# A change to a kernel

A Trainium2 kernel in raw Bass. Each change is traced through the code before it is run; then its result is given, and at the end why.

## The inputs

From the reference program:

~~~python
D_MODEL = 1024
BATCH = 1
SEQ = 512
DEPTH = 2
HEAD_DIM = 64
N_RET = 6
N_NSA = 6
N_KV = 2
HPG = N_NSA // N_KV
N_GM = 4
GM_DIM = 64
RET_W = N_RET * HEAD_DIM
NSA_W = N_NSA * HEAD_DIM
GM_W = N_GM * GM_DIM
MIX_W = RET_W + NSA_W + GM_W
RET_CHUNK = 128
CMP_LEN = 32
CMP_STRIDE = 16
SEL_BLOCK = 64
N_SEL = 16
WINDOW = 512
Q_BLOCK = 128
GM_CHUNK = 128
N_BUCKETS = 32
MAX_DISTANCE = 128
ROPE_THETA = 10000.0
D_FF = -(-8 * D_MODEL // (3 * 256)) * 256
SPLIT_SIZES = (RET_W, RET_W, RET_W, RET_W, NSA_W, 3 * 2 * N_KV * HEAD_DIM, 3 * N_NSA, 2 * GM_W)
IN_W = sum(SPLIT_SIZES)
EPS = 1e-6
BIG = 1e9
NEG = -1e30
GRID_W = 64
CTX_LEN = 256
N_MIXERS = 2
N_DN_LAYERS = (DEPTH + N_MIXERS - 1) // N_MIXERS
N_DA_LAYERS = DEPTH // N_MIXERS
DN_HEADS = 8
DN_DK = 128
DN_DV = 128
DN_CONV = 5
DN_CHUNK = 64
DA_HEADS = 8
DA_DIM = 64
DA_QBLOCK = 128
ROPE_BASE = 10000.0
FFN_HIDDEN = -(-(8 * D_MODEL) // (3 * 256)) * 256
DEEPNORM_ALPHA = (2.0 * DEPTH) ** 0.25
LN_EPS = 1e-5
def setup_inputs(seed=0):
    out = dict(first_inputs(seed))
    for name, value in second_inputs(seed + 1).items():
        if name != "x":
            out[name + "_2"] = value
    return out
def setup_inputs(seed=0):
    import zlib
    import numpy as np
    out = dict(_drawn_inputs(seed))
    spreads = {}
    factors = {'nsa_q_gain': 8.0,
     'nsa_k_gain': 8.0,
     'gm_b': 6.254,
     'ffn_norm': 2.891,
     'ada_b_2': 6.155,
     'dn_norm_g_2': 31.318,
     'da_lambda_2': 4.493,
     'da_subln_g_2': 30.404,
     'rel_bias': 2.91}
    for name, (base, spread) in spreads.items():
        noise = np.random.default_rng([zlib.crc32(name.encode()), seed]).standard_normal(out[name].shape)
        drawn = base * np.exp(spread * noise) if base else spread * noise
        out[name] = jnp.asarray(drawn.astype(out[name].dtype))
    for name, factor in factors.items():
        out[name] = (out[name] * factor).astype(out[name].dtype)
    return out
~~~

## The kernel

This version passes the check below. Parts that the changes do not touch are left out, as marked.

~~~python
import math
import numpy as np
import concourse.bass as bass
from concourse import mybir
from concourse.alu_op_type import AluOpType as ALU
F32 = mybir.dt.float32
F32R = mybir.dt.float32r
ACT = mybir.ActivationFunctionType
AX = mybir.AxisListType
P = 128
EPS = 1e-6
D = 1024
# ... lines 13 to 41 left out
                  ("w2k", 256), ("w2v", 64), ("ws", 512), ("gm_b", 4)):
    SM[_name] = (_at, _n)
    _at += _n
N_SM = _at
C1 = {}
_at = 0
for _name, _n in (("decay", 3072), ("cos", 512), ("sin", 512), ("causal", 128),
                  ("blk", 128), ("flip", 128), ("valid", 1)):
    C1[_name] = (_at, _n)
    _at += _n
N_C1 = _at
def table(*parts):
    out, at = {}, 0
    for name, n in parts:
        out[name] = (at, n)
        at += n
    return out, at
C2, N_C2 = table(("tri", 256), ("gmask", 256), ("imask", 256), ("b16", 64), ("corner16", 64), ("eye", 64), ("zero_eye", 64), ("norm_g", 128),
                  ("ln", 48))
DN, N_DN = table(("conv", 60), ("alog", 8), ("dt", 8))
N_WAB = 2 * 16
C3, N_C3 = table(("subln_column", 1))
C0 = {"ident": (0, 128), "ones": (128, 128)}
N_C0 = 256
def t5_bucket(dist):
    n = np.maximum(dist, 0)
    nf = np.maximum(n, 1).astype(np.float32)
    large = 16 + (np.log(nf / np.float32(16)) / np.float32(math.log(8)) * np.float32(16)).astype(np.int32)
    return np.where(n < 16, n, np.minimum(large, 31))
class Arena:
    def __init__(self, tensor, start, end):
        self.tensor, self.at, self.end = tensor, start, end
    def take(self, *shape):
        n = int(np.prod(shape))
        start, self.at = self.at, self.at + n
        assert self.at <= self.end, (self.at, self.end)
        v = self.tensor[:, start:start + n]
        if len(shape) == 2:
            v = v.rearrange("p (a b) -> p a b", b=shape[1])
        elif len(shape) == 3:
            v = v.rearrange("p (a b c) -> p a b c", b=shape[1], c=shape[2])
        return v
class Chained:
    def __init__(self, eng, sem):
        self.eng, self.sem, self.n = eng, sem, 0
    def link(self, instruction):
        self.n += 1
        instruction.then_inc(self.sem, 1)
        self.eng.wait_ge(self.sem, self.n)
def cols(table, tile, name, *shape):
    at, n = table[name]
    v = tile[:, at:at + n]
    if len(shape) == 2:
        v = v.rearrange("p (a b) -> p a b", b=shape[1])
    return v
class Semaphores:
    def __init__(self, nc):
        sem = nc.alloc_semaphore
        self.sv_taken = sem("sv_taken")
        self.st_ps = sem("st_ps")
        self.vstd_ready = sem("vstd_ready")
        self.ov_summed = sem("ov_summed")
        self.osq_ready = sem("osq_ready")
        self.kn_ps = sem("kn_ps")
        self.vms_ready = sem("vms_ready")
        self.values_ready = sem("values_ready")
        self.hid_ps = sem("hid_ps")
        self.sv_ps = sem("sv_ps")
        self.kcv_ps = sem("kcv_ps")
        self.kn_std = sem("kn_std")
        self.kc_sq = sem("kc_sq")
        self.pt_ready_dve = sem("pt_ready_dve")
        self.v_ready = sem("v_ready")
        self.hid_ready = sem("hid_ready")
        self.st_ready = sem("st_ready")
        self.s_ready = sem("s_ready")
        self.ov_weighted = sem("ov_weighted")
        self.heads_ps = sem("heads_ps")
        self.heads_mixed = sem("heads_mixed")
        self.kb_ready = sem("kb_ready")
# ... lines 122 to 127 stand in the diff
        self.pt_ps = sem("pt_ps")
        self.o_ps = sem("o_ps")
        self.combined_pool = sem("combined_pool")
        self.heads_copied = sem("heads_copied")
        self.mods_loaded = sem("mods_loaded")
        self.ov_ps = sem("ov_ps")
        self.ab_ps = sem("ab_ps")
        self.mods_ready = sem("mods_ready")
        self.ab_done = sem("ab_done")
        self.softplus_ready = sem("softplus_ready")
        self.prefix_ready = sem("prefix_ready")
        self.prefix_turned = sem("prefix_turned")
        self.convolved = sem("convolved")
        self.decay_ps = sem("decay_ps")
        self.neg_abs_ready = sem("neg_abs_ready")
        self.exps_ready = sem("exps_ready")
        self.pt_ready = sem("pt_ready")
        self.lam_exps_ready = sem("lam_exps_ready")
        self.lam_loaded = sem("lam_loaded")
        self.log_decay_ready = sem("log_decay_ready")
        self.qkv_silu = sem("qkv_silu")
        self.lam_sums_ready = sem("lam_sums_ready")
        self.nstd_ready = sem("nstd_ready")
        self.tok_taken = sem("tok_taken")
        self.sq_ready = sem("sq_ready")
        self.stat_done = sem("stat_done")
        self.combined = sem("combined")
        self.tok_done = sem("tok_done")
        self.head_normed = sem("head_normed")
        self.swap_landed = [sem(f"swap_landed{i}") for i in range(4)]
        self.head_sq_ready = sem("head_sq_ready")
        self.head_ms_ready = sem("head_ms_ready")
        self.gate_rows_loaded = sem("gate_rows_loaded")
        self.head_sq_summed = sem("head_sq_summed")
        self.head_std_ready = sem("head_std_ready")
        self.padding_ready = sem("padding_ready")
        self.pool_events = sem("pool_events")
        self.pe_events = sem("pe_events")
        self.act_events = sem("act_events")
        self.dve_events = sem("dve_events")
        self.loaded = sem("loaded")
        self.pe_chain = sem("pe_chain")
        self.dve_chain = sem("dve_chain")
        self.pool_chain = sem("pool_chain")
        self.act_chain = sem("act_chain")
        self.arrived = sem("arrived")
        self.mm_taken = sem("mm_taken")
        self.lo_ready = sem("lo_ready")
        self.piece_used = sem("piece_used")
        self.mm_done = sem("mm_done")
        self.x_hi_ready = sem("x_hi_ready")
        self.hs_ready = sem("hs_ready")
        self.tr_done = sem("tr_done")
        self.tr_taken_act = sem("tr_taken_act")
        self.x_lo_ready = sem("x_lo_ready")
        self.x_added = sem("x_added")
        self.stats_ready = sem("stats_ready")
        self.var_ready = sem("var_ready")
        self.dev_ready = sem("dev_ready")
        self.centred = sem("centred")
        self.head_scaled = sem("head_scaled")
        self.x_normed = sem("x_normed")
        self.centred_dve = sem("centred_dve")
        self.rows_loaded = sem("rows_loaded")
        self.silu_ready = sem("silu_ready")
        self.hid_taken = sem("hid_taken")
        self.gate_ps = sem("gate_ps")
        self.hs_used = sem("hs_used")
        self.last_inverse = sem("last_inverse")
        self.last_scaled = sem("last_scaled")
        self.last_shifted = sem("last_shifted")
        self.hs_hi_ready = sem("hs_hi_ready")
        self.std_ready = sem("std_ready")
        self.cond_ready = sem("cond_ready")
        self.ostd_ready = sem("ostd_ready")
        self.meansq_ready = sem("meansq_ready")
        self.squares_ready = sem("squares_ready")
        self.cond_padded = sem("cond_padded")
        self.cond_loaded = sem("cond_loaded")
        self.ng_turned = sem("ng_turned")
# ... lines 208 to 231 left out
        self.used_in = {
# ... lines 233 to 245 left out
            "da": span(self.p_ready, self.arrived),
# ... lines 247 to 269 left out
    S = Semaphores(nc)
    k.S = S
# ... lines 272 to 287 left out
    k.psum = nc.alloc_psum_tensor("psum", [P, 8, 512], F32)
    k.ps = k.psum[:, :, :]
# ... lines 290 to 297 left out
    tiles = Arena(xt_operands, 0, 2 * KT * SEQ).take(16, SEQ)
# ... lines 299 to 329 left out
    k.both = lambda nt: (k.xTh, k.xTl) if nt > NT1 else (k.x1h, k.x1l)
# ... lines 331 to 459 left out
    for _ in range(n):
# ... lines 461 to 467 left out
    dve, S = e.eng, k.S
# ... lines 469 to 508 left out
def no_pool(k, e, _=None):
    pass
def setup_act(k, e):
    act, S, T = e.eng, k.S, k.T
# ... lines 513 to 529 left out
    dve, S = e.eng, k.S
# ... lines 531 to 541 left out
    S = k.S
# ... lines 543 to 547 left out
    S = k.S
# ... lines 549 to 552 left out
    S = k.S
# ... lines 554 to 556 left out
    S = k.S
# ... lines 558 to 564 left out
    S = k.S
# ... lines 566 to 571 left out
    for i, (at, n) in enumerate(((0, 512), (512, 384))):
        last = pe.matmul(k.ps[:, flip_bank(h) + i, 0:n], flip, k.hankel[:, h, at:at + n], start=True, stop=True)
    last.then_inc(S.flip_ps, 1)
def flips_dve(k, dve, h):
    S = k.S
# ... lines 577 to 581 left out
        at = 415 - P * i
        ins = dve.tensor_copy(k.biasc[:, h, i, 0:N_CMP], flipped[:, at:at + 16 * (N_CMP - 1) + 1:16])
    ins.then_inc(S.flip_taken, 1)
class Turn:
# ... lines 586 to 591 left out
    def each(self):
        return [(n, kt, t0, slice(t0 * P, (t0 + m) * P)) for n, (kt, t0, m) in enumerate(self.jobs)]
class TurnPe:
    def __init__(self, k, pe, src, turn, released, source=None, made=None, made_from=0):
        self.k, self.pe, self.src, self.turn, self.released, self.n = k, pe, src, turn, released, 0
# ... lines 597 to 617 left out
def turn_scaled_act(k, e, dst, turn, scale=None, before={}):
    act, S = e.eng, k.S
# ... lines 620 to 625 left out
def turn_scaled_dve(k, e, dst, turn, scale=None, halfway=None, before={}):
    dve, S = e.eng, k.S
# ... lines 628 to 639 left out
def turn_shifted_act(k, e, dst, turn, scale, shift, before={}):
    act, S = e.eng, k.S
# ... lines 642 to 647 left out
def turn_shifted_dve(k, e, dst, turn, before={}):
    dve, S = e.eng, k.S
    def rest(n):
        _, kt, t0, span = turn.each()[n]
# ... lines 652 to 665 left out
    act, S = e.eng, k.S
# ... lines 667 to 676 left out
    dve, S = e.eng, k.S
# ... lines 678 to 684 left out
    act, S = e.eng, k.S
# ... lines 686 to 691 left out
def rms_dve(k, e, name, turn, before={}):
    dve, S = e.eng, k.S
# ... lines 694 to 697 left out
def in_t_pe(k, e, slot):
    pe, S = e.eng, k.S
# ... lines 700 to 704 left out
    turn = TurnPe(k, pe, k.hn, IN_TURN, S.x_lo_ready)
    turn.upto(4)
    for g in range(13):
# ... lines 708 to 720 left out
        for kt in range(KT):
# ... lines 722 to 728 left out
            last = product3(k, pe, k.ps[:, g % 4, :], pair(w, slice(at, at + P)), pair((k.x1h, k.x1l), kt),
# ... lines 730 to 735 left out
        at = NG_AT + 2 * NG * kt
# ... lines 737 to 745 left out
        last = pe.transpose(k.ps[:, 5, 2 * NG * t:2 * NG * (t + 1)], k.tmp[0:2 * NG, t * P:(t + 1) * P],
                            k.ident[0:2 * NG, 0:2 * NG])
    last.then_inc(k.S.ng_turned, 1)
def pair(v, *index):
    return tuple(part[(slice(None),) + index] for part in v)
def in_t_act(k, e, _):
    act, S = e.eng, k.S
# ... lines 753 to 772 left out
    dve, S = e.eng, k.S
# ... lines 774 to 808 left out
def in_tok_pe(k, e, slot):
    pe, S = e.eng, k.S
# ... lines 811 to 816 left out
    for c in range(3):
        for part in range(2):
            w = take_split(k, pe, slot, 2 * c + part)
            for t in range(NT1):
# ... lines 821 to 825 left out
                for i in range(4 if n >= NT1 or part else 0):
                    last = product3(k, pe, k.ps[:, 4 + t, :], pair((k.x1h, k.x1l), 4 * part + i, slice(t * P, (t + 1) * P)),
                                    pair(w, slice(512 * i, 512 * i + 512)), part == 0 and i == 0, part == 1 and i == 3)
                if part == 1:
                    last.then_inc(S.tok_done, 1)
            if c == 0 and part == 0:
                for i in range(4):
                    quarter_ready(k, pe, i)
                    for t in range(NT1):
                        product3(k, pe, k.ps[:, 4 + t, :], pair((k.x1h, k.x1l), i, slice(t * P, (t + 1) * P)),
                                 pair(w, slice(512 * i, 512 * i + 512)), i == 0, False)
            piece_used(k, slot)
def in_tok_act(k, e, _):
    act, S = e.eng, k.S
# ... lines 840 to 847 left out
    for n in range(12):
# ... lines 849 to 857 left out
        out, ps = k.tok[:, t, c, :], k.ps[:, 4 + n % 4, :]
        if c == 0:
            act.activation(out, ps, ACT.Copy).then_inc(S.tok_taken, 1)
        elif c == 1:
# ... lines 862 to 866 left out
    dve, S = e.eng, k.S
# ... lines 868 to 890 left out
def compress_hidden_pe(k, pe, slot):
    S = k.S
    pe.wait_ge(S.kb_ready, 4)
    for j in range(2):
        w1 = take_raw(k, pe, slot).rearrange("p (l c) -> p l c", c=64)
        for l in range(32):
            a, r = divmod(l, 16)
            for g in range(2):
                rows = slice(64 * g, 64 * g + 64)
                rhs = k.kb[rows, 2 * j + a, :].rearrange("p (n r) -> p n r", r=16)[:, a:a + N_CMP, r]
                last = pe.matmul(k.ps[0:64, 6 + g, 32 * j:32 * j + N_CMP], w1[rows, l, :], rhs,
# ... lines 902 to 907 left out
    S = k.S
# ... lines 909 to 915 left out
    S = k.S
# ... lines 917 to 922 left out
        last = pe.matmul(k.ps[0:N_CMP, 7, 64 + 64 * g:128 + 64 * g], k.hidc[0:64, 2 + g, 0:N_CMP], w2v[0:64, :],
                         start=True, stop=True)
# ... lines 925 to 931 left out
    S = k.S
# ... lines 933 to 947 left out
    S = k.S
# ... lines 949 to 966 left out
    S = k.S
# ... lines 968 to 989 left out
def retention_pe(k, e, slot):
    pe, S = e.eng, k.S
    def scores(p):
        for n, (j, g) in enumerate(RET_SCORES):
            rows = slice(64 * g, 64 * g + 64)
            if p:
                pe.wait_ge(S.st_ready, 8 * (p - 1) + last_in_bank(j, g))
            if p == 1 and j == 2:
                pe.wait_ge(S.sv_taken, 2 * g + 2)
            pe.matmul(ret_scores(k, j, g), k.tt[rows, 3 + p, j * P:(j + 1) * P], k.tt[rows, p, j * P:SEQ],
                      start=True, stop=True).then_inc(S.st_ps, 1)
    def values(p):
# ... lines 1002 to 1004 left out
        elif p == 1:
# ... lines 1006 to 1014 left out
    def turned_back(p):
# ... lines 1016 to 1018 left out
        last.then_inc(S.o_ps, 1)
    scores(0)
# ... lines 1021 to 1025 left out
    scores(1)
    turned_back(0)
    values(1)
    scores(2)
# ... lines 1030 to 1034 left out
def retention_act(k, e, _):
    act, S = e.eng, k.S
    compress_act(k, act)
    act.activation(k.small[:, 254:255], k.eps, ACT.Exp)
    for p in range(RET_PAIRS):
        act.wait_ge(S.heads_ps, p + 1)
        act.activation(k.ret_turned(p), k.ps[:, ret_bank(p), :], ACT.Copy).then_inc(S.heads_copied, 1)
        act.wait_ge(S.o_ps, p + 1)
# ... lines 1043 to 1045 left out
    dve, S = e.eng, k.S
# ... lines 1047 to 1091 left out
def nsa_pe(k, e, slot, behind_scores):
    pe, S = e.eng, k.S
    def scores(s):
        hp, i, br = PAIRS[s]
        for g in range(2):
            rows = slice(64 * g, 64 * g + 64)
            if s >= 2:
                pe.wait_ge(S.s_ready, 2 * (s - 2) + g + 1)
            keys = k.kc[rows, 0:N_CMP] if br == 0 else k.tt[rows, 10 + br, 0:(i + 1) * P]
            pe.matmul(k.ps[:, 2 * (s % 2) + g, 0:pair_keys(s)], k.tt[rows, 6 + hp, i * P:(i + 1) * P], keys,
                      start=True, stop=True).then_inc(S.s_ps, 1)
    def turn(v):
        nk = pair_keys(v)
        for g in range(2):
            pe.wait_ge(S.p_ready, 2 * v + g + 1)
            if v >= 1:
                pe.wait_ge((S.pt_ready, S.pt_ready_dve)[g], v)
            for j in range(0, nk, P):
                m = min(P, nk - j)
                last = pe.transpose(k.ps[0:m, 4 + g, j:j + P], k.pexp(v, g)[:, j:j + m], k.ident)
            last.then_inc(S.pt_ps, 1)
    def weigh(v):
        hp, i, br = PAIRS[v]
        b = v // 3
        if v % 3 == 0 and b >= 2:
            pe.wait_ge(S.ov_taken, b - 1)
        for g in range(2):
            pe.wait_ge((S.pt_ready, S.pt_ready_dve)[g], v + 1)
            at = VCOLS * (3 * g + br)
            out = k.ps[:, 6 + b % 2, at:at + VCOLS]
            if br == 0:
                last = pe.matmul(out, k.ptr(v, g)[0:N_CMP, 0:P], k.vcs[0:N_CMP, g, :], start=True, stop=True)
            else:
                for j in range(i + 1):
                    last = pe.matmul(out, k.ptr(v, g)[:, j * P:(j + 1) * P], k.vs[:, j, br - 1, g, :],
                                     start=j == 0, stop=j == i)
            last.then_inc(S.ov_ps, 1)
    for j in range(N_PAIRS // 2 + 2):
        turned_too = 1 <= j <= N_PAIRS // 2
        if j < N_PAIRS // 2:
            scores(2 * j)
            scores(2 * j + 1)
# ... lines 1134 to 1137 left out
        if j >= 2:
            weigh(2 * j - 3)
# ... lines 1140 to 1144 left out
        if turned_too:
            weigh(2 * j - 2)
def nsa_act(k, e, _):
    act, S = e.eng, k.S
    for s in range(N_PAIRS + 2):
        if 1 <= s <= N_PAIRS:
            v = s - 1
            nk = pair_keys(v)
            for g in range(2):
# ... lines 1154 to 1156 left out
                act.activation(k.pexp(v, g)[:, 0:nk], k.sneg(v, g)[:, 0:nk], ACT.Exp,
                               bias=k.nmax[:, 2 * v + g:2 * v + g + 1], scale=-1.0).then_inc(S.p_ready, 1)
# ... lines 1159 to 1168 left out
def nsa_dve(k, e, behind_biased):
    dve, S = e.eng, k.S
    def biased(s, g):
        hp, i, br = PAIRS[s]
        nk, h = pair_keys(s), hp + 3 * g
        dve.wait_ge(S.s_ps, 2 * s + g + 1)
        if s >= 2:
            dve.wait_ge(S.p_ready, 2 * (s - 2) + g + 1)
# ... lines 1177 to 1213 left out
def nsa_pool(k, e, _=None):
    pool, S = e.eng, k.S
# ... lines 1216 to 1223 left out
        hp, i, _ = PAIRS[3 * b]
# ... lines 1225 to 1229 left out
def rows_pe(k, e, slot, xT, nt, chunks, turn=None):
    pe, S = e.eng, k.S
    def product(c, part, t, i, w):
        return product3(k, pe, k.ps[:, (c * nt + t) % 8, :], pair(xT, 4 * part + i, slice(t * P, (t + 1) * P)),
                        pair(w, slice(512 * i, 512 * i + 512)), part == 0 and i == 0, part == 1 and i == 3)
# ... lines 1235 to 1263 left out
    turn = TurnPe(k, e.eng, k.mix, ROWS_TURN[NT1], k.S.x_lo_ready, made=k.S.head_scaled, made_from=RET_AT // P)
# ... lines 1265 to 1269 left out
    S = k.S
# ... lines 1271 to 1282 left out
    dve, S = e.eng, k.S
# ... lines 1284 to 1289 left out
def ffn_pe(k, e, slot, xT, hs, nt, between=None, late=None, turn=None):
    pe, S = e.eng, k.S
    def down(w, c, f, t):
# ... lines 1293 to 1300 left out
        last = product3(k, pe, k.ps[:, 4 * (1 - c) + t, :], pair(hs[j % len(hs)], slice(t * P, (t + 1) * P)),
                        pair(w, slice(512 * (f % 4), 512 * (f % 4) + 512)), f == 0, f == FT - 1)
        if f == FT - 1:
            last.then_inc(S.mm_done, 1)
    for f in range(FT):
# ... lines 1306 to 1308 left out
        for half in range(2):
            for kt in range(KT):
# ... lines 1311 to 1315 left out
                last = product3(k, pe, k.ps[:, 2 * (f % 2) + half, 0:nt * P], pair(w, slice(c, c + P)), pair(xT, kt),
# ... lines 1317 to 1339 left out
    for _ in range(2):
        piece_used(k, slot)
def ffn_act(k, e, silu, hid, hs, nt, between=None, late=None):
    act, S = e.eng, k.S
# ... lines 1344 to 1366 left out
    dve, S = e.eng, k.S
# ... lines 1368 to 1414 left out
    S = k.S
    buffer = n % 2 if n < len(ADA_AT) else 0
    before = n - 2 if n < len(ADA_AT) else n - 1
# ... lines 1418 to 1423 left out
    S = k.S
# ... lines 1425 to 1438 left out
    S = k.S
    pe.wait_ge(S.ada_row0, KT * (group + 1))
    pe.wait_ge(S.ada_row1, KT * (group + 1))
    for row in range(2):
# ... lines 1443 to 1447 left out
    S = k.S
# ... lines 1449 to 1452 left out
        last = pe.transpose(k.ps[:, bank, P * blk:P * blk + P], k.ada_out[:, group, P * blk:P * blk + P], k.ident)
    last.then_inc(S.ada_tr, 1)
def ada_take_dve(k, dve, group):
    S = k.S
# ... lines 1457 to 1461 left out
    S = k.S
# ... lines 1463 to 1467 left out
    pe, S = e.eng, k.S
# ... lines 1469 to 1482 left out
    turn = TurnPe(k, pe, k.hn, FFN1_TURN, S.x_lo_ready)
# ... lines 1484 to 1488 left out
    act, S, T = e.eng, k.S, k.T
# ... lines 1490 to 1493 left out
def cond_pool(k, e, _=None):
# ... lines 1495 to 1499 left out
    act, S, T = e.eng, k.S, k.T
# ... lines 1501 to 1553 left out
def place2(k, arena, arena_end, x_mem):
# ... lines 1555 to 1563 left out
    rows = Arena(k.arena_operands, rt_at, rt_at + 1024)
    k.prefix_rows, k.pick = rows.take(512), rows.take(512)[:, 0:2 * NT2]
# ... lines 1566 to 1622 left out
    k.aq = a.take(HEADS, SEQ)
    k.ak = a.take(HEADS, NT2 * P)
# ... lines 1625 to 1645 left out
    turn = TurnPe(k, pe, k.x, FFN_TURN[nt], k.S.tr_taken_act, source)
# ... lines 1647 to 1653 left out
def modt_act(k, e, layer, which, nt, before={}):
    turn_shifted_act(k, e, k.both(nt), FFN_TURN[nt], mod_scale(k, layer, which), mod_shift(k, layer, which), before)
def modt_dve(k, e, nt, before={}):
# ... lines 1657 to 1662 left out
    S = k.S
# ... lines 1664 to 1676 left out
        row = (c // 4) * P + 32 * (c % 4) + n % 2
# ... lines 1678 to 1684 left out
    act, S, T = e.eng, k.S, k.T
# ... lines 1686 to 1693 left out
    modt_act(k, e, 0, 0, NT2, before={4: [constants]})
# ... lines 1695 to 1699 left out
SEGS = ((0, 512, 0), (512, 256, 516))
def qkv_dst(k, n):
    return (k.qT[:, n, :] if n < 4 else k.kT[:, n - 4, :]) if n < 8 else k.vT[n % 4]
def head_columns_pe(k, pe, slot, n, segs, turn=None, between=None):
    S = k.S
# ... lines 1705 to 1708 left out
    for s, (at, m, _) in enumerate(segs):
        for kt in range(KT):
# ... lines 1711 to 1715 left out
            last = product3(k, pe, k.ps[:, 2 * (n % 2) + s, 0:m], pair(k.w, slice(col, col + P)),
                            pair((k.xTh, k.xTl), kt, slice(at, at + m)), kt == 0, kt == KT - 1)
# ... lines 1718 to 1722 left out
def gate_products_pe(k, pe):
    pe.wait_ge(k.S.hs_ready, 1)
    for s, (at, m, _) in enumerate(SEGS):
# ... lines 1726 to 1733 left out
        last = pe.transpose(k.ps[:, 6, 2 * N_WAB * t:2 * N_WAB * (t + 1)], k.ab[0:2 * N_WAB, t * P:(t + 1) * P],
                            k.ident[0:2 * N_WAB, 0:2 * N_WAB])
# ... lines 1736 to 1745 left out
def head_turned_pe(k, pe, v):
    S = k.S
# ... lines 1748 to 1750 left out
    elif v == HALF:
        pe.wait_ge(S.head_ms_ready, 3)
    elif v > HALF:
        pe.wait_ge(S.tr_taken_act, first_turns(k) + v - HALF)
    for t in range(NT2):
        last = pe.transpose(k.ps[:, turn_banks(v)[t // 4], (t % 4) * P:(t % 4) * P + P], qkv_dst(k, v)[:, t * P:(t + 1) * P],
                            k.ident)
    last.then_inc(S.tr_done, 1)
def head_turned_act(k, act, v):
    S = k.S
# ... lines 1761 to 1772 left out
    S = k.S
# ... lines 1774 to 1782 left out
ROW_PARTS = (slice(0, 2 * NT2), slice(64, 64 + 2 * NT2))
# ... lines 1784 to 1800 left out
def qkv_pe(k, e, slot, _):
    pe = e.eng
    turn = modt_turn_pe(k, pe, NT2) if k.half == 0 else None
    for n in range(N_QKV + 2):
        if n == N_QKV:
            pe.wait_ge(k.S.mm_taken, N_QKV - 1)
        if n < N_QKV:
            head_columns_pe(k, pe, slot, n, SEGS, turn)
# ... lines 1809 to 1833 left out
    S = k.S
# ... lines 1835 to 1840 left out
    S = k.S
# ... lines 1842 to 1845 left out
def qkv_act(k, e, _):
    act, S = e.eng, k.S
# ... lines 1848 to 1852 left out
    for n in range(N_QKV + 2):
        if 1 <= n <= N_QKV:
            v = n - 1
            act.wait_ge(S.convolved, v + 1)
            for at, m, to in SEGS:
                last = act.activation(qkv_dst(k, v)[:, at:at + m], k.conv[v % 2][:, to:to + m], ACT.Silu)
            last.then_inc(S.qkv_silu, 1)
        if n < N_QKV:
# ... lines 1861 to 1863 left out
            for s, (at, m, to) in enumerate(SEGS):
# ... lines 1865 to 1888 left out
    S = k.S
# ... lines 1890 to 1898 left out
    S = k.S
# ... lines 1900 to 1905 left out
    S = k.S
# ... lines 1907 to 1910 left out
def norms_folded_dve(k, dve, e):
    S = k.S
# ... lines 1913 to 1916 left out
    for d in range(2):
        half = slice(4 * d, 4 * d + 4)
# ... lines 1919 to 1921 left out
    for d in range(2):
        half = slice(4 * d, 4 * d + 4)
# ... lines 1924 to 1928 left out
    dve, S = e.eng, k.S
# ... lines 1930 to 1938 left out
        for at, end in ((0, 2), (514, 518), (774, 776)):
# ... lines 1940 to 1991 left out
    at = {}
    for engine, ops in ORDERS.items():
        n = 0
        for turn in range(N_STEPS + LAST_BACK):
# ... lines 1996 to 2009 left out
    return tuple((taker, s, of) for taker, of in TAKEN_BOTH[name]) if d == BOTH else ((TAKEN[name], s, d),)
def rings():
    place, last = {}, {}
# ... lines 2013 to 2029 left out
        engine, n = AT[name, s, d]
# ... lines 2031 to 2052 left out
BLOCKS = tuple(slice(32 * n, 32 * n + 32) for n in range(4))
PAIRED = (slice(0, 64), slice(64, P))
def inner(r):
    return slice(r.start % 64, r.start % 64 + 32)
def halves(d):
    return (slice(0, 64), slice(64, P)) if d == 0 else (slice(64, P), slice(0, 64))
# ... lines 2059 to 2062 left out
def scan_pe(k, e, slot, _):
# ... lines 2064 to 2082 left out
    def blocks(out, lhs, rhs, tiles=BLOCKS):
# ... lines 2084 to 2089 left out
    def of(d, name, a=None):
# ... lines 2091 to 2103 left out
        at = 2 * CHUNKS[d][s] + d
# ... lines 2105 to 2161 left out
    def z0(s):
# ... lines 2163 to 2166 left out
        for h in range(HALF):
            for d in range(2):
                for rows, _ in quarters(d):
                    last = pe.matmul(out[rows, h, :], k.buf[d]["wy"][rows, 1, h, :], k.buf[d]["wy"][rows, 0, h, :],
                                     start=True, stop=True)
        st.done(last)
    def y1(s):
# ... lines 2174 to 2177 left out
        for h in range(HALF):
            for d in range(2):
                for rows, others in quarters(d):
                    last = pe.matmul(out[rows, h, :], k.buf[d]["low"][others, h, rows], k.buf[d]["x"][others, h, others],
                                     start=True, stop=True)
        st.done(last)
    def xx1(s):
# ... lines 2185 to 2188 left out
        for h in range(HALF):
            for rows in BLOCKS:
                last = pe.matmul(out[rows, h, :], k.both_buf["z0"][rows, h, :], k.both_buf["y1"][rows, h, :],
                                 start=True, stop=True)
        st.done(last)
    def w2y2(s):
# ... lines 2195 to 2198 left out
        for h in range(HALF):
            for d in range(2):
                rows, others = halves(d)
                x, low = k.buf[d]["x"], k.buf[d]["low"]
                pe.matmul(w[rows, h, :], x[rows, h, rows], k.ident[rows, rows], start=True, stop=True)
                last = pe.matmul(y[rows, h, :], low[others, h, rows], x[others, h, others], start=True, stop=True)
        st.done(last)
    def xx2(s):
# ... lines 2207 to 2210 left out
        for h in range(HALF):
            for rows in PAIRED:
                last = pe.matmul(out[rows, h, :], k.both_buf["w2"][rows, h, :], k.both_buf["y2"][rows, h, :],
# ... lines 2214 to 2231 left out
def scan_act(k, e, _):
# ... lines 2233 to 2267 left out
    def v1c(s, d):
        if runs("v1c", s):
            st.begin("v1c", s, d, (("xx1", BOTH),))
            for rows, others in quarters(d):
                last = act.activation(k.buf[d]["x"][rows, :, others], small(k, "xx1", s, BOTH)[rows, :, :], ACT.Copy)
# ... lines 2273 to 2289 left out
def scan_dve(k, e, _):
# ... lines 2291 to 2336 left out
    def v1c(s, d):
        if runs("v1c", s):
            st.begin("v1c", s, d, (("xx1", BOTH),))
            for rows, others in quarters(d):
                last = dve.tensor_copy(k.buf[d]["x"][rows, :, others], small(k, "xx1", s, BOTH)[rows, :, :])
# ... lines 2342 to 2346 left out
    def v2a(s, d):
        if runs("v2a", s):
            rows, others = halves(d)
            st.begin("v2a", s, d, (("xx2", BOTH),))
            st.done(dve.tensor_copy(k.buf[d]["x"][rows, :, others], middle(k, "xx2", s, BOTH)[rows, :, :]))
# ... lines 2352 to 2414 left out
    act, S = e.eng, k.S
# ... lines 2416 to 2422 left out
    dve, S = e.eng, k.S
# ... lines 2424 to 2442 left out
    act, S, T = e.eng, k.S, k.T
# ... lines 2444 to 2455 left out
    dve, S = e.eng, k.S
# ... lines 2457 to 2467 left out
    turn = TurnPe(k, e.eng, k.mixed[src], ROWS_TURN[nt], k.S.x_lo_ready, made=k.S.head_scaled if src == "a" else None)
# ... lines 2469 to 2481 left out
    before = {q: [first.quarter] for q in range(QUARTERS)}
# ... lines 2483 to 2489 left out
        before = {0: [scaled(0), scaled(1), first.quarter], 1: [scaled(2), first.quarter], 2: [scaled(3), first.quarter],
                  3: [scaled(4), scaled(5), scaled(6), scaled(7), first.quarter]}
# ... lines 2492 to 2499 left out
    dve, S = e.eng, k.S
# ... lines 2501 to 2503 left out
        row = k.gt[:, gate + t // 4, 512 * c:512 * c + 512]
# ... lines 2505 to 2524 left out
    dve, S = e.eng, k.S
# ... lines 2526 to 2532 left out
    act, S = e.eng, k.S
    act.wait_ge(S.var_ready, 1)
    act.activation(k.small[:, 120:120 + nt], k.small[:, 112:112 + nt], ACT.Sqrt).then_inc(S.dev_ready, 1)
def normed_act(k, e, index, nt, rows):
    act, S = e.eng, k.S
# ... lines 2538 to 2540 left out
    act.dma_start(rows, k.T["ln"][index:index + 1].broadcast_to([P, 2, D])).then_inc(S.rows_loaded, 16)
def normed_dve(k, e, nt):
    dve, S = e.eng, k.S
# ... lines 2544 to 2546 left out
def rows_pool(k, e, rows, nt):
    pool, S = e.eng, k.S
    pool.wait_ge(S.rows_loaded, 16)
    for t in range(nt):
        e.link(pool.tensor_tensor(k.x[:, t, :], k.x[:, t, :], rows[:, 0, :], ALU.mult))
        pool.tensor_tensor(k.x[:, t, :], k.x[:, t, :], rows[:, 1, :], ALU.add).then_inc(S.x_normed, 1)
def row_dve(k, dve, rows, t, beta):
    S, x = k.S, k.x[:, t, :]
    if beta:
        dve.wait_ge(S.x_normed, t + 1)
        dve.tensor_tensor(x, x, rows[:, 1, :], ALU.add).then_inc(S.combined, 1)
    else:
        dve.wait_ge(S.rows_loaded, 16)
        dve.tensor_tensor(x, x, rows[:, 0, :], ALU.mult).then_inc(S.x_normed, 1)
def last_act(k, e):
    act, S = e.eng, k.S
# ... lines 2563 to 2576 left out
    pool, S = e.eng, k.S
# ... lines 2578 to 2582 left out
def last_dve(k, e, n):
    dve, S = e.eng, k.S
    c, t = divmod(n, NT1)
    half = slice(512 * c, 512 * c + 512)
# ... lines 2587 to 2610 left out
    ffn_pe(k, e, slot, k.both(NT1), k.hs_ring, NT1, turn=normed_turn_pe(k, e.eng, NT1))
# ... lines 2612 to 2637 left out
def ffn_all_pe(k, e, slot, _):
    pe, S = e.eng, k.S
    xT = k.both(NT2)
    spin_pe(k, pe, k.c2[:, 0:512], 3, 2)
    turn = normed_turn_pe(k, pe, NT2)
    for f in range(FT):
# ... lines 2644 to 2646 left out
        for half in range(2):
            for s, (at, m) in enumerate(ALL_SEGS):
                for kt in range(KT):
# ... lines 2650 to 2654 left out
                    last = product3(k, pe, k.ps[:, 4 * (f % 2) + 2 * half + s, 0:m], pair(w, slice(c, c + P)),
                                    pair(xT, kt, slice(at, at + m)), kt == 0, kt == KT - 1)
        piece_used(k, slot)
        last.then_inc(S.gate_ps, 1)
    def down(w, c, part, i, t):
        f = 4 * part + i
        j = FT * c + f
        n, bank = down_job(c, t)
# ... lines 2663 to 2667 left out
        last = product3(k, pe, k.ps[:, bank, :],
                        pair(hs_whole(k, j), slice(t * P, (t + 1) * P)),
                        pair(w, slice(512 * i, 512 * i + 512)), f == 0, f == FT - 1)
# ... lines 2671 to 2690 left out
    act, S = e.eng, k.S
# ... lines 2692 to 2711 left out
    dve, S = e.eng, k.S
# ... lines 2713 to 2745 left out
def dap_pe(k, e, slot, _):
    pe, S = e.eng, k.S
    spin_pe(k, pe, k.c2[:, 0:512], 3, 2)
    turn = normed_turn_pe(k, pe, NT2)
    for n in range(16):
        head_columns_pe(k, pe, slot, n, SEGS if n >= 8 else SEGS[:1], turn)
# ... lines 2752 to 2755 left out
    for c in range(2):
        for part in range(2):
            w = take_split(k, pe, slot, 8 + 2 * c + part)
            for t in range(NT2):
# ... lines 2760 to 2764 left out
                for i in range(4):
                    last = product3(k, pe, v_bank(k, n),
                                    pair((k.xTh, k.xTl), 4 * part + i, slice(t * P, (t + 1) * P)),
                                    pair(w, slice(512 * i, 512 * i + 512)), part == 0 and i == 0, part == 1 and i == 3)
                if part == 1:
                    last.then_inc(S.tok_done, 1)
            piece_used(k, slot)
    pe.wait_ge(S.tok_taken, 8)
    spin_pe(k, pe, k.c2[:, 0:512], 0, 3)
def da_dst(k, n):
    return k.aq[:, n, :] if n < 8 else k.ak[:, n - 8, :]
def da_swapped(k, n):
    return k.av[:, 4 + n % 4 // 2, 512 * (n % 2):512 * (n % 2) + 512]
def every_other(v, h):
    return v[h:P:2, :]
def dap_act(k, e, _):
    act, S, T = e.eng, k.S, k.T
    normed_act(k, e, 1, NT2, k.lnrow_at[1])
    act.dma_start(k.c3, T["c3"]).then_inc(S.loaded, 16)
    modt_act(k, e, 1, 0, NT2)
    act.dma_start(k.rotary, T["rotary"]).then_inc(S.loaded, 16)
    act.dma_start(k.lamt[:, 0:128].rearrange("p (a b) -> p a b", b=64), T["lam"][0:1].broadcast_to([P, 2, 64])).then_inc(S.lam_loaded, 16)
    act.dma_start(k.rb.rearrange("p (a b) -> p a b", b=64)[:, 0:2, :], T["lam"][1:2].broadcast_to([P, 2, 64])).then_inc(S.lam_loaded, 16)
    for n in range(16):
        if n == 8:
            gate_rows_act(k, e, 1)
        act.wait_ge(S.mm_done, n + 1)
        ins = act.activation(da_dst(k, n)[:, 0:512], k.ps[:, 2 * (n % 2), :], ACT.Copy,
                             scale=-HD ** -0.5 if n < 8 else 1.0)
        if n >= 8:
            ins = act.activation(da_dst(k, n)[:, 512:768], k.ps[:, 2 * (n % 2) + 1, 0:256], ACT.Copy)
        ins.then_inc(S.mm_taken, 1)
        if n >= 4:
            act.wait_ge(S.stat_done, n - 3)
        act.wait_ge(S.mm_taken, n + 1)
        for h in range(2):
            act.dma_start(every_other(da_swapped(k, n), h), every_other(da_dst(k, n)[:, 0:512], 1 - h)).then_inc(S.swap_landed[n % 4], 16)
    act.wait_ge(S.combined, NT1)
    for n in range(2 * NT2):
        c, t = divmod(n, NT2)
        act.wait_ge(S.tok_done, n + 1)
        if n == 4:
            act.wait_ge(S.stat_done, 16)
        act.activation(k.av[:, t, 512 * c:512 * c + 512], v_bank(k, n), ACT.Copy).then_inc(S.tok_taken, 1)
    act.wait_ge(S.lam_sums_ready, 1)
    act.activation(k.lamt[:, 130:132], k.lamt[:, 128:130], ACT.Exp).then_inc(S.lam_exps_ready, 1)
    act.wait_ge(S.gate_rows_loaded, 64)
def dap_dve(k, e, _):
    dve, S = e.eng, k.S
    normed_dve(k, e, NT2)
    first = FirstPiece(k, e)
    modt_dve(k, e, NT2, {**{2 * q: [first.quarter] for q in range(QUARTERS)}, KT + 1: [lambda: split_dve(k, e, 1)]})
    split_dve(k, e, 2)
    dve.wait_ge(S.loaded, 32)
    dve.wait_ge(S.lam_loaded, 32)
    lam = k.lamt[:, 0:128].rearrange("p (a b) -> p a b", b=64)
    e.link(dve.tensor_tensor(lam, lam, k.rb.rearrange("p (a b) -> p a b", b=64)[:, 0:2, :], ALU.mult))
    dve.tensor_reduce(k.lamt[:, 128:130], lam, AX.X, ALU.add).then_inc(S.lam_sums_ready, 1)
    for n in range(16):
        if n % 2 == 0 and n >= 4:
            split_dve(k, e, n // 2 + 1)
        if n >= 8:
            row_dve(k, dve, k.lnrow_at[1], *divmod(n - 8, 2))
        x = da_dst(k, n)[:, 0:512]
        dve.wait_ge(S.swap_landed[n % 4], 32 * (n // 4 + 1))
        if n:
            dve.wait_ge(S.stat_done, n)
        e.link(dve.tensor_tensor(k.ra, x, k.rotary[:, 0, :], ALU.mult))
        e.link(dve.tensor_tensor(da_swapped(k, n), da_swapped(k, n), k.rotary[:, 1, :], ALU.mult))
        dve.tensor_tensor(x, k.ra, da_swapped(k, n), ALU.add).then_inc(S.stat_done, 1)
    for n in range(9, 12):
        split_dve(k, e, n)
    dve.wait_ge(S.lam_exps_ready, 1)
    e.link(dve.tensor_tensor(k.lamt[:, 132:133], k.lamt[:, 131:132], k.lamt[:, 130:131], ALU.subtract))
    e.link(dve.tensor_scalar(k.lamt[:, 133:134], k.lamt[:, 132:133], -LAMBDA_INIT, None, ALU.add))
AUNITS = [(h, i) for h in range(HEADS) for i in range(NT1)]
KEYS = NT2 * P
HALF_KEYS = 384
def da_pe(k, e, slot, _):
    pe, S = e.eng, k.S
    n = len(AUNITS)
# ... lines 2846 to 2861 stand in the diff
            pe.wait_ge(S.combined_pool, v + 1)
        if v or part:
            pe.wait_ge(S.pt_ready, 2 * v + part)
        for j in range(3):
            at = HALF_KEYS * part + j * P
            last = pe.transpose(k.ps[:, 6, j * P:(j + 1) * P], k.ap[v % 3][:, 0, at:at + P], k.ident)
        last.then_inc(S.pt_ps, 1)
    def weigh(v):
        h, i = AUNITS[v]
        pe.wait_ge(S.pt_ready, 2 * v + 2)
        if v:
            pe.wait_ge(S.ov_taken, v)
        for j in range(NT2):
            last = pe.matmul(k.ps[:, 7, 0:P], k.apt[v % 2][:, j * P:(j + 1) * P], k.av[:, j, h * P:(h + 1) * P],
# ... lines 2876 to 2894 stand in the diff
    def turned_half(v, part):
        act.wait_ge(S.pt_ps, 2 * v + part + 1)
        if v >= 2 and part == 0:
            act.wait_ge(S.ov_ps, v - 1)
        at = HALF_KEYS * part
        act.activation(k.apt[v % 2][:, at:at + HALF_KEYS], k.ps[:, 6, 0:HALF_KEYS], ACT.Copy).then_inc(S.pt_ready, 1)
    for u in range(n + 2):
        for c in range(2):
# ... lines 2903 to 2909 stand in the diff
                               scale=-1.0, accum_out=k.asum[:, 2 * u + c:2 * u + c + 1]).then_inc(S.p_ready, 1)
            if u >= 2 and c == 1:
                turned_half(u - 2, 1)
    act.activation(k.small[:, 254:255], k.eps, ACT.Sqrt)
    act.wait_ge(S.head_ms_ready, 1)
    act.activation(k.small[:, 64:64 + 8 * NT1], k.small[:, 64:64 + 8 * NT1], ACT.Sqrt).then_inc(S.head_std_ready, 1)
def da_dve(k, e, _):
    dve, S = e.eng, k.S
# ... lines 2918 to 2924 stand in the diff
            v = u - 4
            h, i = AUNITS[v]
            dve.wait_ge(S.ov_ps, v + 1)
            dve.tensor_scalar(k.amix[:, i, h * P:(h + 1) * P], k.ps[:, 7, 0:P], k.arec[:, 2 * v:2 * v + 1],
# ... lines 2929 to 2934 stand in the diff
            dve.tensor_tensor_reduce(out=k.asq, in0=unit, in1=unit, scale=1.0, scalar=0.0, op0=ALU.mult, op1=ALU.add,
                                     accum_out=k.small[:, 8 * i + h:8 * i + h + 1]).then_inc(S.head_sq_summed, 1)
        if 1 <= u <= n:
            v = u - 1
            rec, fac = k.arec[:, 2 * v:2 * v + 2], k.afac[:, v:v + 1]
            dve.wait_ge(S.p_ready, 2 * v + 2)
# ... lines 2941 to 2948 stand in the diff
            dve.scalar_tensor_tensor(p[:, 0, :], p[:, 1, :], fac, p[:, 0, :], ALU.mult, ALU.add).then_inc(S.combined, 1)
    part = 1.0 - LAMBDA_INIT
    dve.wait_ge(S.head_sq_summed, n)
    dve.tensor_scalar(k.small[:, 64:64 + 8 * NT1], k.small[:, 0:8 * NT1], 1.0 / (P * part ** 2), EPS / part ** 2, ALU.mult,
                      ALU.add).then_inc(S.head_ms_ready, 1)
    dve.wait_ge(S.head_std_ready, 1)
    dve.reciprocal(k.small[:, 0:8 * NT1], k.small[:, 64:64 + 8 * NT1])
def da_pool(k, e, _):
    pool, S = e.eng, k.S
    for u in range(len(AUNITS)):
        pool.wait_ge(S.factor_ready, u + 1)
        p = k.ap[u % 3][:, :, HALF_KEYS:KEYS]
        e.link(pool.tensor_tensor(p[:, 1, :], p[:, 1, :], k.afac[:, u:u + 1].broadcast_to([P, HALF_KEYS]), ALU.mult))
        pool.tensor_tensor(p[:, 0, :], p[:, 0, :], p[:, 1, :], ALU.add).then_inc(S.combined_pool, 1)
PER_HALF = [(qkv_pe, qkv_act, qkv_dve, no_pool, None), (scan_pe, scan_act, scan_dve, scan_pool, None)]
AFTER = [(z_pe, z_act, z_dve, no_pool, None), (proj_pe, proj_act, proj_dve, no_pool, ("o", NT2)),
         (ffn_all_pe, ffn_all_act, ffn_all_dve, ffn_all_pool, None), (dap_pe, dap_act, dap_dve, no_pool, None),
         (da_pe, da_act, da_dve, da_pool, None),
         (proj_pe, proj_act, proj_dve, no_pool, ("a", NT1)), (ffn3_pe, ffn3_act, ffn3_dve, ffn3_pool, None)]
def second_pe(k, e, slot):
    for k.half in range(2):
        for f, _, _, _, arg in PER_HALF:
            f(k, e, slot, arg)
            stage_end(k, e, "pe")
    for f, _, _, _, arg in AFTER:
        f(k, e, slot, arg)
        stage_end(k, e, "pe")
def second_act(k, e):
    for k.half in range(2):
        for _, f, _, _, arg in PER_HALF:
            f(k, e, arg)
            stage_end(k, e, "act")
    for _, f, _, _, arg in AFTER:
        f(k, e, arg)
        stage_end(k, e, "act")
    e.eng.wait_ge(k.S.stored, 16 * NT1)
def second_dve(k, e):
    for k.half in range(2):
        for _, _, f, _, arg in PER_HALF:
            f(k, e, arg)
            stage_end(k, e, "dve")
    for _, _, f, _, arg in AFTER:
        f(k, e, arg)
        stage_end(k, e, "dve")
def second_pool(k, e):
    for half in range(2):
        for (_, _, _, f, arg), stage in zip(PER_HALF, (f"qkv{half}", "scan")):
            f(k, e, arg)
            stage_end_pool(k, e, stage)
    for (_, _, _, f, arg), stage in zip(AFTER, ("z", "projo", "ffn_all", "dap", "da", "proja", "ffn3")):
        f(k, e, arg)
        stage_end_pool(k, e, stage)
def k_tiles(w):
    return w.reshape(-1, P, w.shape[1]).transpose(1, 0, 2)
def chunk_slabs(w):
    return [k_tiles(w[:, c:c + 512]).reshape(P, SLAB) for c in range(0, w.shape[1], 512)]
def ffn_slabs(gate, up, down):
    out = []
    for f in range(0, FT, 2):
        out.append(np.concatenate([k_tiles(m[:, (f + i) * P:(f + i + 1) * P]).reshape(P, KT * P)
                                   for i in range(2) for m in (gate, up)], axis=1))
    for c in range(2):
        for f0, nf in ((0, 8), (8, 8), (16, 6)):
            part = k_tiles(down[f0 * P:(f0 + nf) * P, 512 * c:512 * c + 512]).reshape(P, nf * 512)
            out.append(np.concatenate([part, np.zeros((P, SLAB - nf * 512), np.float32)], axis=1))
    return out
def head_slabs(w):
    return [k_tiles(w[:, c:c + 512]).reshape(P, KT, 2, 256).transpose(0, 2, 1, 3).reshape(P, SLAB)
            for c in range(0, w.shape[1], 512)]
def ada_pieces(w):
    return list(w.reshape(KT, P, 3, PIECE).transpose(2, 0, 1, 3).reshape(ADA_PIECES, P, PIECE))
def layer_slabs(w_in, w_out, gate_up, w_down, w1):
    nq = [w_in[:, 1536 + 64 * h:1600 + 64 * h] for h in range(N_NSA)]
    kv = [w_in[:, 1920 + P * i:1920 + P * (i + 1)] for i in range(6)]
    groups = [w_in[:, P * i:P * (i + 1)] for i in range(6)]
    groups += [np.concatenate([nq[i], nq[i + 3]], axis=1) for i in range(3)]
    groups += [kv[0], kv[1], kv[2], kv[4]]
    tiles = [k_tiles(g).reshape(P, 1024) for g in groups]
    ng = k_tiles(w_in[:, 2688:2706])
    ng = np.concatenate([ng, np.zeros_like(ng)], axis=2).reshape(P, KT * 2 * NG)
# ... lines 3029 to 3063 left out
def small_params(v):
    out = np.zeros((DEPTH, P, N_SM), np.float32)
    for l in range(DEPTH):
        def put(name, a, rows=P):
            at, n = SM[name]
            out[l, :rows, at:at + n] = a
# ... lines 3070 to 3174 left out
~~~

## The check

Each version is built for the chip and then run in the instruction-level simulator with its race detector on. The run must end, and the outputs must be finite and agree with the reference within bounds. A version can fail by a data race, a semaphore race, a deadlock, NaN or inf, wrong values, a read of memory that it has not written, or a refusal by the build. The simulator fills memory that was never written with NaN and refuses most reads of bytes that still belong to an earlier tile.

## Change 1, to the kernel above

~~~diff
--- before.py
+++ after.py
@@ -122,6 +122,7 @@
         self.o_taken = sem("o_taken")
         self.vsq_ready = sem("vsq_ready")
         self.p_ready = sem("p_ready")
+        self.middle_bank_written = sem("middle_bank_written")
         self.factor_ready = sem("factor_ready")
         self.s_ps = sem("s_ps")
         self.ov_taken = sem("ov_taken")
@@ -2846,16 +2847,17 @@
     def scores(u):
         h, i = AUNITS[u]
         if u >= 2:
-            pe.wait_ge(S.p_ready, 2 * u - 1)
-        elif u == 1:
-            pe.wait_ge(S.p_ready, 1)
-        for at, m, _ in SEGS:
-            for c in range(2):
-                rows = slice(64 * c, 64 * c + 64)
-                last = pe.matmul(da_scores(k, u, c)[:, at:at + m], k.aq[rows, h, i * P:(i + 1) * P],
-                                 k.ak[rows, h, at:at + m], start=True, stop=True)
-                if at:
-                    last.then_inc(S.s_ps, 1)
+            pe.wait_ge(S.p_ready, 2 * u - 2)
+        for c, at, m in ((0, 0, 512), (1, 0, 256), (1, 256, 512), (0, 512, 256)):
+            rows = slice(64 * c, 64 * c + 64)
+            if (c, at) == (0, 512):
+                pe.wait_ge(S.middle_bank_written, u + 1)
+            last = pe.matmul(da_scores(k, u, c)[:, at:at + m], k.aq[rows, h, i * P:(i + 1) * P],
+                             k.ak[rows, h, at:at + m], start=True, stop=True)
+            if at:
+                last.then_inc(S.s_ps, 1)
+            elif c == 1:
+                last.then_inc(S.middle_bank_written, 1)
     def turn(v, part):
         if part == 0:
             pe.wait_ge(S.combined, v + 1)
@@ -2876,19 +2878,21 @@
                              start=j == 0, stop=j == NT2 - 1)
         last.then_inc(S.ov_ps, 1)
     spin_pe(k, pe, k.c2[:, 0:512], 7, 1)
-    for u in range(n + 3):
-        if u < n:
-            scores(u)
-        if 2 <= u < n + 2:
-            turn(u - 2, 0)
-        if u >= 3:
-            weigh(u - 3)
-        if 2 <= u < n + 2:
-            turn(u - 2, 1)
+    for pair in range(0, n + 2, 2):
+        if pair < n:
+            scores(pair)
+            scores(pair + 1)
+        for v in (pair - 2, pair - 1):
+            if v >= 0:
+                turn(v, 0)
+                if v >= 1:
+                    weigh(v - 1)
+                turn(v, 1)
+    weigh(n - 1)
     spin_pe(k, pe, k.c2[:, 0:512], 0, 3)
 def da_scores(k, u, c):
-    b = 2 * ((2 * u + c) % 3)
-    return k.ps[:, b:b + 2, :].rearrange("p a b -> p (a b)")[:, 0:KEYS]
+    b = 3 * (u % 2)
+    return k.ps[:, b:b + 3, :].rearrange("p a b -> p (a b)")[:, KEYS * c:KEYS * c + KEYS]
 def da_act(k, e, _):
     act, S = e.eng, k.S
     n = len(AUNITS)
@@ -2903,7 +2907,7 @@
             if u >= 2 and c == 0:
                 turned_half(u - 2, 0)
             if u < n:
-                act.wait_ge(S.o_ps, 2 * u + c + 1)
+                act.wait_ge(S.o_ps, 2 * u + 2)
                 if u >= 3 and c == 0:
                     act.wait_ge(S.pt_ps, 2 * (u - 2))
                 act.activation(k.ap[u % 3][:, c, :], da_scores(k, u, c), ACT.Exp, bias=k.amin[:, 2 * u + c:2 * u + c + 1],
@@ -2918,7 +2922,7 @@
     n = len(AUNITS)
     def lowest(u, c):
         at = 2 * u + c
-        dve.wait_ge(S.s_ps, at + 1)
+        dve.wait_ge(S.s_ps, 2 * u + 2)
         dve.tensor_reduce(k.amin[:, at:at + 1], da_scores(k, u, c), AX.X, ALU.min).then_inc(S.o_ps, 1)
     for u in range(n + 4):
         if u >= 4:
@@ -2929,6 +2933,7 @@
                               None, ALU.mult).then_inc(S.ov_taken, 1)
         if u < n:
             lowest(u, 0)
+            lowest(u, 1)
         if u >= 4:
             unit = k.amix[:, i, h * P:(h + 1) * P]
             dve.wait_ge(S.ov_taken, v + 1)
@@ -2941,8 +2946,6 @@
             e.link(dve.reciprocal(rec, k.asum[:, 2 * v:2 * v + 2]))
             dve.scalar_tensor_tensor(fac, rec[:, 1:2], k.asum[:, 2 * v:2 * v + 1], k.lamt[:, 133:134],
                                      ALU.mult, ALU.mult).then_inc(S.factor_ready, 1)
-        if u < n:
-            lowest(u, 1)
         if 1 <= u <= n:
             p = k.ap[v % 3][:, :, 0:HALF_KEYS]
             dve.wait_ge(S.factor_ready, v + 1)
~~~

### Trace

1. The hunks, in diff order.
 - A semaphore `middle_bank_written` is created between `p_ready` and `factor_ready`.
 - `scores(u)`: the wait becomes `p_ready >= 2u-2` for `u >= 2`, and the `u == 1` wait goes. Four matmuls run in a new order, with a wait before the last.
 - The PE loop goes by pairs: two `scores`, then `turn`, `weigh`, `turn` for two units, with `weigh(n - 1)` last.
 - `da_scores`: units alternate between banks 0-2 and 3-5, with 768 columns per `c`.
 - ACT waits `o_ps >= 2u+2`.
 - DVE waits `s_ps >= 2u+2`, and `lowest(u, 1)` moves up beside `lowest(u, 0)`.

2. Bank geometry. `KEYS` is 768 and three banks hold 1536 fp32. For u=0, (0,0,512) fills bank 0. (1,0,256) covers columns 768-1023, the upper half of bank 1. (1,256,512) covers 1024-1535, exactly bank 2. (0,512,256) covers 512-767, the lower half of bank 1. No matmul crosses a bank, and all 768 keys of each `c` are written. For u=1 the banks are 3, 4 and 5; u=31 uses 3-5 as well. Banks 6 and 7 remain for `turn` and `weigh`. The regrouped view is contiguous and each `c` slice is 768 wide.

3. Do two row tiles write bank 1 at once? `c=0` uses rows 0-63 and `c=1` rows 64-127. The Trainium skill's PSUM page says different row tiles may not access one bank at the same time, and that software must separate them. The (1,0,256) matmul has `at == 0` and `c == 1`, so it increments `middle_bank_written`. Before (0,512,256) stands `pe.wait_ge(S.middle_bank_written, u + 1)`. One increment per unit gives 1 at u=0, 2 at u=1 and 32 at u=31, so only that unit's completed matmul meets the wait. The neighbours (0,0,512) and (1,256,512) lie in other banks. The collision is closed.

4. Does the second `start=True` in bank 1 spoil the first half? The same page says `first_mm` clears the written bits, not the data. Each half is a single matmul with `start=True, stop=True`, and nothing accumulates on either half afterwards. The upper half keeps its values.

5. Reuse of a bank set. `scores(2)` waits for `p_ready >= 2`, both exponentials of unit 0; `scores(17)` waits for 32, all through unit 15; `scores(31)` waits for 60, all through unit 29. The last user of the set is always u-2. Each exponential follows both DVE reductions through `o_ps`, so this wait covers DVE readers too.

6. Do ACT and DVE meet in the shared middle bank? `act.wait_ge(S.o_ps, 2 * u + 2)` holds both exponentials until both reductions of that unit are complete. The next reductions use the other three banks; reductions for u+2 need new scores, which wait for the exponentials of u. DVE itself waits `s_ps >= 2u+2`; the increments come on (1,256,512) and (0,512,256), two per unit. The TensorE page states that matmuls complete in program order, so the two uncounted matmuls are finished as well. Both `amin` columns are also covered. No two engines share a bank here.

7. First trip: `scores(0)` and `scores(1)` now run without a `p_ready` wait, writing banks 0-5 at once. Could the preceding stage still read bank 4 or 5? `stage_end` and `v_bank` are not printed. However, the retained entry already reads `aq`/`ak` and writes banks 0-3 and 7 with no local wait before unit 0, so the entry depends on stage separation. The printed lines show no reader left over, and unit 1 uses banks disjoint from unit 0.

8. Can the paired order deadlock? Take PE iteration pair=16.
 - `scores(16)` and `scores(17)` need exponentials 14 and 15. ACT trip 15 first needs `turned_half(13, 0)`, hence `turn(13, 0)`, which iteration 14 issued; its `pt_ps >= 26` needs turns through 12, also issued.
 - `turn(14, 0)` needs `combined >= 15` and `pt_ready >= 28`. DVE trip 15 needs `weigh(11)`, issued in iteration 14. ACT supplies 28 after exponential (15,1) by `turned_half(13, 1)`.
 - `weigh(13)` needs `ov_taken >= 13`, from DVE trip 16, whose wait is `weigh(12)`, issued in iteration 14.
 - `turn(14, 1)` needs `pt_ready >= 29`: `turned_half(14, 0)` follows `turn(14, 0)` and `ov_ps >= 13`, already met.
 - `turn(15, 0)` needs `combined >= 16`: DVE trip 16 reduces scores 16, already issued, then combines 15. Its `pt_ready >= 30` follows exponentials 16 and `turn(14, 1)`.
 - `weigh(14)` needs `ov_taken >= 14`, from DVE trip 17 after `weigh(13)`; `turn(15, 1)` follows `turned_half(15, 0)`.
 Every dependency points back in PE order. The pool's only wait on another engine here is `factor_ready`, produced before the combine.

9. The ends. In pair=0 the `v` values are -2 and -1, so no turn runs. Pair=2 turns 0, turns 1 and weighs 0 between the halves of turn 1. Pair=32 issues no scores, turns 30 and 31, and weighs 29 and 30. `weigh(31)` then needs `pt_ready >= 64` and `ov_taken >= 31`, supplied by ACT trip 33 and DVE trip 34. DVE trip 35 takes unit 31. There are 32 weighs and 64 turned halves, each once. The final spin on bank 0 follows all exponentials.

10. SBUF rings. `ap[u % 3]` is rewritten after `pt_ps >= 2(u-2)`, meaning turns through u-3 are done, in the same issue order of halves. `apt[v % 2]` waits for `ov_ps >= v-1`, meaning `weigh(v-2)`. Bank 6 is held by `pt_ready` and bank 7 by `ov_taken`. The paired order does not relax any of these.

11. The moved `lowest(u, 1)`: `lowest` binds its own `at` and changes neither `v` nor `h, i`, so the later `unit` line still sees u-4. The removed line carried only that call. The new semaphore lies in creation order inside `span(self.p_ready, self.arrived)`; the body of `span` is left out, and the name has one use stage, so its counts start from zero.

12. Forecast. The riskiest new access is (0,512,256), writing the middle bank beside the other row tile; `pe.wait_ge(S.middle_bank_written, u + 1)` closes it. Nothing traced fails, and the remaining doubt is the unseen stage entry for banks 4 and 5. The version is expected to pass.

Verdict before the run: it passes the check (chance of passing: 86 in 100).

### Result

The version passed the check. It also gave the right result on a Trainium2 chip.

## Why change 1 passed

A near version failed with a data race:

~~~text
PsumBankConflict: PSUM bank conflict (core 0): PE WRITE(psum) and the earlier PE WRITE(psum) both use PSUM bank 1, partitions 0-31, and nothing orders them: the earlier instruction is PE instruction #16589 and engine PE is only synchronized with PE instructions through #16586. PSUM collision: two Tensor Engine matmuls from different row tiles (stationary operands at SBUF partitions 64 and 0, tiling mode 64x128) write the same PSUM bank quadrant (partitions 0-127 and 0-127) without ordering. The PE array runs different row tiles of one tiling mode concurrently; on trn2 this is NRT error 1004 (PSUM_COLLISION) at 4 or more fp32 columns per matmul and silently wrong sums at 1-2 columns.
[cut]
~~~

From that version to this one:

~~~diff
--- before.py
+++ after.py
@@ -123,4 +123,5 @@
         self.vsq_ready = sem("vsq_ready")
         self.p_ready = sem("p_ready")
+        self.middle_bank_written = sem("middle_bank_written")
         self.factor_ready = sem("factor_ready")
         self.s_ps = sem("s_ps")
@@ -2850,8 +2851,12 @@
         for c, at, m in ((0, 0, 512), (1, 0, 256), (1, 256, 512), (0, 512, 256)):
             rows = slice(64 * c, 64 * c + 64)
+            if (c, at) == (0, 512):
+                pe.wait_ge(S.middle_bank_written, u + 1)
             last = pe.matmul(da_scores(k, u, c)[:, at:at + m], k.aq[rows, h, i * P:(i + 1) * P],
                              k.ak[rows, h, at:at + m], start=True, stop=True)
             if at:
                 last.then_inc(S.s_ps, 1)
+            elif c == 1:
+                last.then_inc(S.middle_bank_written, 1)
     def turn(v, part):
         if part == 0:
~~~

The riskiest place is the middle bank of each unit. The new `da_scores` packs both score sets into three banks, `b = 3 * (u % 2)`. `(1, 0, 256)` therefore fills the upper half of bank 1 or 4 from rows 64-127, and `(0, 512, 256)` the lower half from rows 0-63.

The PSUM page says that different row tiles may not access one PSUM bank at the same time and that software must order them; the message states the same rule. Here the first matmul increments `middle_bank_written`, and `pe.wait_ge(S.middle_bank_written, u + 1)` stands before the second. There is one increment per unit, so only that unit's finished write meets the wait.

The near version differs by exactly those lines. Its run reported two PE writes to bank 1, with stationary operands at partitions 64 and 0. The message gives no source lines, but these two are the matmuls of `scores` that write bank 1 from those two row tiles, and adding a wait between them removed the report. The kernel before the change needed no such wait between the matmuls of one unit, because within a unit each `c` had its own two banks.

`start=True` clears written bits, not data, and each half is one matmul, so the neighbouring half survives. Reuse of a bank set waits on `p_ready >= 2 * u - 2`, which covers unit u-2. ACT's `o_ps >= 2 * u + 2` keeps the exponentials off a bank that DVE is still reading. The version also gave the right result on a chip.

The trace in hindsight. The forecast was right. Step 3 decided it: it found the two row tiles in one bank and the wait between them. Recounted values agree: `p_ready` 2, 32 and 60 for units 2, 17 and 31; `pt_ready >= 64` and `ov_taken >= 31` before the last `weigh`. Step 7 rested on left-out stage-entry lines, step 11 on the unprinted body of `span`, and the final-spin remark in step 9 on the unprinted `spin_pe`. The pass leaves no fault seen from the entry of banks 4 and 5 or from the semaphore's starting count; the chip's right result agrees.

To carry over. When scores from different PE row tiles are packed so that two matmuls of one tiling mode write the same PSUM bank quadrant, check that a completion wait or an explicit drain separates those two matmuls, even though both are issued by the same engine and write disjoint columns.
